# A change to a kernel

A Trainium2 kernel in raw Bass. Each change is traced through the code before it is run; then its result is given, and at the end why.

## The inputs

From the reference program:

~~~python
D_MODEL = 1024
BATCH = 1
SEQ = 512
DEPTH = 1
DEC_BATCH = 8
DEC_SEQ = 1
PAST_LEN = 4096
PAGE_SIZE = 128
HG_HEADS = 8
HG_FDIM = 64
HG_IDIM = 64
HG_W = HG_HEADS * HG_FDIM
HG_IW = HG_HEADS * HG_IDIM
RET_HEADS = 4
RET_DK = 128
RET_DV = 128
RET_QW = RET_HEADS * RET_DK
RET_VW = RET_HEADS * RET_DV
D_FF = 2816
CONV_W = 3
PLE_DIM = 256
CHUNK = 64
ROPE_BASE = 10000.0
EPS = 1e-6
IN_SPLITS = (HG_W, HG_W, HG_IW, HG_IW, RET_QW, RET_QW, RET_VW, RET_VW, D_MODEL, D_MODEL)
IN_COLS = 2 * HG_W + 2 * HG_IW + 2 * RET_QW + 2 * RET_VW + 2 * D_MODEL
kernel_name = 'hybrid_hgrn2_retention_convffn_step'
_drawn_inputs = setup_inputs
def setup_inputs(seed: int = 0) -> dict:
    key = jax.random.key(seed)
    ks = jax.random.split(key, 24)
    def nrm(k, shape, scale):
        return jax.random.normal(k, shape, jnp.float32) * scale
    def gain(k, shape):
        return 1.0 + 0.05 * jax.random.normal(k, shape, jnp.float32)
    return {
        'x_prompt': nrm(ks[0], (BATCH, SEQ, D_MODEL), 1.0),
        'x_sample': nrm(ks[1], (DEC_BATCH, DEC_SEQ, D_MODEL), 1.0),
        'state_hgrn': nrm(ks[2], (DEPTH, DEC_BATCH, HG_HEADS, HG_FDIM, HG_IDIM), 0.5),
        'state_ret': nrm(ks[3], (DEPTH, DEC_BATCH, RET_HEADS, RET_DK, RET_DV), 1.0),
        'state_conv': nrm(ks[4], (DEPTH, DEC_BATCH, CONV_W - 1, D_FF), 1.0),
        'p_prompt': nrm(ks[5], (DEPTH, BATCH, SEQ, PLE_DIM), 1.0),
        'p_sample': nrm(ks[6], (DEPTH, DEC_BATCH, DEC_SEQ, PLE_DIM), 1.0),
        'lb_logits': nrm(ks[7], (DEPTH + 1, HG_W), 0.5),
        'w_in': nrm(ks[8], (DEPTH, D_MODEL, IN_COLS), D_MODEL ** -0.5),
        'g_mix': gain(ks[9], (DEPTH, D_MODEL)),
        'g_hg_out': gain(ks[10], (DEPTH, HG_IW)),
        'g_ret_out': gain(ks[11], (DEPTH, RET_VW)),
        'w_br_hg': nrm(ks[12], (DEPTH, HG_IW, D_MODEL), HG_IW ** -0.5),
        'w_br_ret': nrm(ks[13], (DEPTH, RET_VW, D_MODEL), RET_VW ** -0.5),
        'w_out': nrm(ks[14], (DEPTH, D_MODEL, D_MODEL), D_MODEL ** -0.5),
        'g_ffn': gain(ks[15], (DEPTH, D_MODEL)),
        'w_up': nrm(ks[16], (DEPTH, D_MODEL, 2 * D_FF), D_MODEL ** -0.5),
        'conv_w': nrm(ks[17], (DEPTH, CONV_W, D_FF), CONV_W ** -0.5),
        'conv_b': nrm(ks[18], (DEPTH, D_FF), 0.01),
        'w_down': nrm(ks[19], (DEPTH, D_FF, D_MODEL), D_FF ** -0.5),
        'g_ple': gain(ks[20], (DEPTH, D_MODEL)),
        'w_ple': nrm(ks[21], (DEPTH, PLE_DIM, D_MODEL), PLE_DIM ** -0.5),
        'w_ple_gate': nrm(ks[22], (DEPTH, D_MODEL, D_MODEL), D_MODEL ** -0.5),
        'g_final': gain(ks[23], (D_MODEL,)),
    }
def setup_inputs(seed=0):
    import zlib
    import numpy as np
    out = dict(_drawn_inputs(seed))
    spreads = {}
    factors = {'g_hg_out': 3.11, 'g_ret_out': 3.579, 'conv_b': 8.0, 'g_ple': 26.488}
    for name, (base, spread) in spreads.items():
        noise = np.random.default_rng([zlib.crc32(name.encode()), seed]).standard_normal(out[name].shape)
        drawn = base * np.exp(spread * noise) if base else spread * noise
        out[name] = __import__('jax').numpy.asarray(drawn.astype(out[name].dtype))
    for name, factor in factors.items():
        out[name] = (out[name] * factor).astype(out[name].dtype)
    return out
~~~

## The kernel

This version passes the check below. Parts that the changes do not touch are left out, as marked.

~~~python
import concourse.bass as bass
from concourse import mybir
from contextlib import ExitStack
NT = 512
NS = 8
TT = NT + NS
HT = TT // 2
DM = 1024
DC = DM // 128
CH = 128
NCH = NT // CH
LV = 7
# ... lines 13 to 15 left out
EPS = 1e-6
WMAX = FC // 2 * 128
YSPLIT = 384
# ... lines 19 to 26 stand in the diff
        self.eng, self.sem, self.base, self.k, self.it, self.per = eng, sem, 0, 0, 0, 0
        self.after = after
    def loop(self, it, per):
        self.base, self.k, self.it, self.per = self.base + self.k, 0, it, per
    def end(self, rounds):
        assert self.k == self.per, (self.k, self.per)
        self.base, self.k, self.it, self.per = self.base + rounds * self.per, 0, 0, 0
# ... lines 34 to 39 left out
def hybrid_layer(nc, x_prompt, x_sample, state_hgrn, state_ret, state_conv, p_prompt, p_sample,
# ... lines 41 to 44 left out
    fp, fr, u32 = mybir.dt.float32, mybir.dt.float32r, mybir.dt.uint32
    ALU, ACT = mybir.AluOpType, mybir.ActivationFunctionType
    MUL, ADD, SUB = ALU.mult, ALU.add, ALU.subtract
# ... lines 48 to 51 left out
    wup_v, wdn_v, wpl_v, wpg_v = tiles(w_up), tiles(w_down), tiles(w_ple), tiles(w_ple_gate)
# ... lines 53 to 58 stand in the diff
        for n in shape[1:]:
# ... lines 60 to 82 left out
    ones128 = r("ones128", [128, 128])
    ones1024 = r("ones1024", [128, 128])
    vc = r("vc", [128, 136])
    lbt = r("lbt", [128, 6, 4])
    eps = r("eps", [128, 1])
    ssx = r("ssx", [128, 8])
    ot = r("ot", [128, 512])
    ident = cst[:, offs["ident"]:offs["ident"] + 128]
    blk64 = cst[:, offs["blk64"]:offs["blk64"] + 128]
    headsel = cst[:, offs["headsel"]:offs["headsel"] + 2]
# ... lines 93 to 98 left out
    gam = cst[:, offs["gam"]:offs["gam"] + 4]
    r = Region(49152, 49152 + 33280)
    xah = r("xah", [128, DC, TT], fr)
    xal = r("xal", [128, DC, TT], fr)
# ... lines 103 to 105 left out
    fT = r("fT", [128, 4, TT])
    qT = r("qT", [128, 4, TT])
    qr = r("qr", [128, 4, TT])
    G1 = r.at
    lq = [r(f"lq{i}", [128, 4, CH]) for i in range(4)]
    lk = [r(f"lk{i}", [128, 4, CH]) for i in range(4)]
# ... lines 112 to 115 left out
    v8h = r("v8h", [NS, 512])
# ... lines 117 to 119 left out
    kr = r("kr", [128, 4, TT])
    vr = r("vr", [128, NCH, 512])
    v8r = r("v8r", [NS, 512])
    grt = r("grt", [128, 4, TT])
    vst = r("vst", [128, 512])
    tl = [None] + [r(f"tl{i}", [128, 4, CH >> i]) for i in range(1, LV + 1)]
    sbd = r("sbd", [128, 4, 128])
# ... lines 127 to 135 stand in the diff
    rss = r("rss", [128, 16])
    smp = r("smp", [128, 2, NS])
    one = r("one", [128, 1])
# ... lines 139 to 151 left out
    ss = at("ss", [128, 8, 64], r.at)
    zq = [at(f"zq{i}", [128, 4, 2, CH // 2], o)
          for i, o in enumerate((T0 + 10400, r.at + 2048, r.at - 2048, T0 + 3 * TT * 4))]
    rsm = r("rsm", [128, 8, 128])
# ... lines 156 to 203 left out
    with ctx:
        def sem(name):
            return ctx.enter_context(nc.semaphore(name))
        acc = [ctx.enter_context(nc.psum_tensor(f"acc{i}", [128, 2, 512], fp)) for i in range(2)]
        lvb = ctx.enter_context(nc.psum_tensor("lvb", [128, 2, 512], fp))
        ob = ctx.enter_context(nc.psum_tensor("ob", [128, 512], fp))
        mb = ctx.enter_context(nc.psum_tensor("mb", [128, 512], fp))
# ... lines 211 to 215 left out
        lv_full = sem("lv_full")
# ... lines 217 to 219 left out
        lv_free = [sem(f"lv_free{i}") for i in range(2)]
        misc_full = sem("misc_full")
        misc_free = sem("misc_free")
# ... lines 223 to 226 left out
        set_up = sem("set_up")
# ... lines 228 to 242 left out
        prep = sem("prep")
        o_ready = sem("o_ready")
        v_full = sem("v_full")
        v_taken = sem("v_taken")
        smp_staged = sem("smp_staged")
        staged = sem("staged")
        outer_ready = sem("outer_ready")
        vst_ready = sem("vst_ready")
        sq_ready = sem("sq_ready")
# ... lines 252 to 257 stand in the diff
        ret_o = sem("ret_o")
# ... lines 259 to 294 left out
        def parts(sec, k, it, per=4):
            return it * per + (SEC[sec][1] + k)
        def tidx(sec, k, it, per=4):
            return it * (per // 2) + (SEC[sec][2] + k) // 2
        def two(ap):
# ... lines 300 to 384 left out
        def _(pe):
            def taken():
                pe.sem_inc(pe_passed, 1)
            def level(n):
                return lvb[:, n % 2, :]
            def wait_level(base, k, it, per):
                pe.wait_ge(lv_free[k % 2], it * (per // 2) + (base + k) // 2)
            def wait_misc(base, k, it, per):
                pe.wait_ge(misc_free, it * per + (base + k))
            def product(sec, k, it, slot, tile, chunks, w0, xh, xl, first=True, last=True, tper=4,
                        wait_unit=True, chunk_wait=None, into=None):
                if wait_unit:
                    pe.wait_ge(hi_ready, unit(sec, k, it) + 1)
                    pe.wait_ge(lo_ready, unit(sec, k, it) + 3)
                if first and into is None:
                    pe.wait_ge(acc_free[tile % 2], tidx(sec, tile, it, tper))
                sums = acc[tile % 2] if into is None else into
                n = len(chunks)
                for i, c in enumerate(chunks):
                    if chunk_wait:
                        chunk_wait(c)
                    w = slice((w0 + i) * 128, (w0 + i + 1) * 128)
                    for q, (wt, xx) in enumerate(((whi, xh), (whi, xl), (wlo, xh))):
                        for b in range(2):
                            mm = pe.matmul(sums[:, b, 0:HT], wt[slot][:, w],
                                           xx[:, c, b * HT:(b + 1) * HT],
                                           start=first and i == 0 and q == 0,
                                           stop=last and i == n - 1 and q == 2)
                if last or len(chunks) == FC // 2:
                    mm.then_inc(part_done, 1)
            C8 = range(DC)
# ... lines 416 to 469 left out
            for b in range(2):
                pe.wait_ge(lv_free[b], 4)
            with pe.Fori(0, 2) as it:
                for k in range(4):
                    product("V", k, it, k % 2, k, C8, 0, xah, xal)
                    if k % 2:
                        pe.wait_ge(acc_free[0], tidx("V", k - 1, it) + 1)
                        pe.wait_ge(v_taken, it * 4 + k)
                        v_transposes()
            def scores(use, it):
                levels = [l for l in (2 * use, 2 * use + 1) if l < LV]
                pe.wait_ge(zq_ready, it * LV + (levels[-1] + 1))
                pe.wait_ge(merged, it * MERGES + (2 * use + 1))
                taken()
                if use == 3:
                    for c in range(4):
# ... lines 486 to 493 stand in the diff
                between()
                product("B", k, it, k % 2, k, range(4, 8), 4, xah, xal, first=False, wait_unit=False)
            with pe.Fori(0, 4) as it:
                def first_scores():
                    pe.wait_ge(v_taken, it * 2 + 9)
# ... lines 499 to 529 stand in the diff
                mm.then_inc(o_ready, 1)
                for h in range(8):
                    mm = pe.matmul(mb[64 * (h % 2):64 * (h % 2) + 64, (h // 2) * 64:(h // 2 + 1) * 64],
                                   khat[:, h * 64:(h + 1) * 64], vst[:, h * 64:(h + 1) * 64],
                                   start=True, stop=True)
# ... lines 535 to 546 stand in the diff
                        mm = pe.matmul(mb[64 * h2:64 * h2 + 64, b:b + 1], ss[:, b, :], qz[:, h2, b:b + 1],
                                       start=True, stop=True)
                mm.then_inc(misc_full, 1)
            pe.wait_ge(v_taken, 17)
            with pe.Fori(0, 4) as it:
# ... lines 552 to 572 stand in the diff
                    out = ob[:, h * 128:(h + 1) * 128]
# ... lines 574 to 603 stand in the diff
            pe.wait_ge(ah_lo, 17)
            with pe.Fori(0, 2) as it:
                for k in range(4):
                    product("D", k, it, k % 2, 2 * k, range(4), 0, ahh, ahl, tper=8)
                    product("D", k, it, k % 2, 2 * k + 1, range(4), 4, arh, arl, tper=8, wait_unit=False)
# ... lines 609 to 697 left out
        def _(act):
# ... lines 699 to 701 left out
            def taken():
                act.sem_inc(act_passed, 1)
# ... lines 704 to 709 left out
            def ahead(sec, k, it, nxt=None):
                if k < 2:
                    hi(sec, k + 2, it)
                elif nxt is None:
                    hi(sec, k - 2, it + 1)
                else:
                    hi(nxt, k - 2, 0)
# ... lines 717 to 749 left out
            with act.Fori(0, 2) as it:
                for k in range(4):
# ... lines 752 to 756 left out
                    else:
# ... lines 758 to 764 left out
                        act.activation(v8h[:, cols], lvb[0:NS, 1, 0:128], ACT.Copy).then_inc(v_taken, 1)
            def chunk(t, c):
                return t[:, :, bass.ds(c * CH, CH)]
            def branch_hi(t, it, n):
                act.wait_ge(a_done, it + (n + 1))
                taken()
                act.activation(chunk(t, it), m4(ot[:]), ACT.Copy).then_inc(ah_hi, 1)
            def pad_queries(l, it):
                act.wait_ge(prep, it * 8 + (l + 1))
                if l >= 4:
                    act.wait_ge(sc_full, it * LV + (l - 3))
                taken()
                hb = 1 << l
                for p in range(2):
                    rows = slice(64 * p, 64 * p + 64)
                    src = lq[l % 4][rows].rearrange("k c (b two h) -> k c b two h", two=2, h=hb)[:, :, :, 1, :]
                    dst = zq[l % 4][rows, :, p, :].rearrange("k c (b h) -> k c b h", h=hb)
# ... lines 782 to 796 stand in the diff
                for k, scale in ((0, 1.0), (1, KSCALE)):
                    done("B", k, it)
                    ahead("B", k, it)
                    act.wait_ge(rot_done, it * 2 + (k + 1))
                    for a, b in ((0, 64), (64, 0)):
# ... lines 802 to 825 stand in the diff
                act.activation(vr[:, :, bass.ds(it * 128, 128)], m4(lvb[:, 0, :]), ACT.Copy).then_inc(v_taken, 1)
# ... lines 827 to 851 stand in the diff
                        for i, t in enumerate((ahh, arh)):
                            act.activation(t[:, it, NT:TT], smp[:, i], ACT.Copy).then_inc(smp_hi, 1)
                    done("C", k, it)
                    ahead("C", k, it)
# ... lines 856 to 869 stand in the diff
            for h2 in range(2):
                act.dma_start(hg_prompt[0, 0].rearrange("(c two) k v -> two k c v", two=2)[h2],
                              state(h2)).then_inc(stored, 16)
# ... lines 873 to 878 left out
            with act.Fori(0, 2) as it:
                for k in range(4):
# ... lines 881 to 884 left out
                    act.activation(xah[:, it * 4 + k, :], m1[:], ACT.Copy).then_inc(mix_hi, 1)
            for j in range(2):
                act.wait_ge(p_full, j + 1)
                act.activation(pxh[:, j, 0:NT], lvb[:, j, :], ACT.Copy).then_inc(p_hi, 1)
# ... lines 889 to 974 left out
        def _(dve):
            def taken():
                dve.sem_inc(dve_passed, 1)
# ... lines 978 to 988 left out
            def ahead(sec, k, it, nxt=None):
                if k < 2:
                    lo(sec, k + 2, it)
                elif nxt is None:
                    lo(sec, k - 2, it + 1)
                else:
                    lo(nxt, k - 2, 0)
# ... lines 996 to 1038 left out
            for it in range(2):
                for k in range(4):
# ... lines 1041 to 1045 left out
                    if k % 2 == 0:
                        dve.wait_ge(sig_ready, it * 2 + (k // 2 + 1))
                        dve.tensor_tensor(two(qT[:, j, :]), ps2(0), two(sg[k // 2][:]), MUL).then_inc(acc_free[0], 1)
                    else:
                        dve.wait_ge(acc_free[1], tidx("A", k, it) + 1)
                        dve.tensor_scalar(fT[:, j, :], sgf[:], lbt[:, 4, bass.ds(it * 2 + k // 2, 1)],
                                          lbt[:, 3, bass.ds(it * 2 + k // 2, 1)], MUL, ADD).then_inc(f_done, 1)
            with dve.Fori(0, 2) as it:
                for k in range(4):
                    done("V", k, it)
                    ahead("V", k, it)
                    if k % 2:
                        dve.wait_ge(sig_ready, it * 2 + (k // 2 + 5))
                        dve.scalar_tensor_tensor(two(ghg[:, it * 2 + k // 2, :]), ps2(1),
                                                 vc[:, bass.ds(it * 2 + (40 + k // 2), 1)],
# ... lines 1061 to 1067 stand in the diff
                    dve.wait_ge(merged, it * MERGES + (n + 1))
                    taken()
                    if n == LV:
                        dve.copy_predicated(
                            sfull[:], ident.bitcast(u32).unsqueeze(1).broadcast_to([128, 8, CH]),
                            lvb[:, 1, 0:8].unsqueeze(2).broadcast_to([128, 8, CH])).then_inc(merged, 1)
# ... lines 1074 to 1076 left out
                    on = msk[:, n * 64:(n + 1) * 64].rearrange("s (b h) -> s b h", h=hb).unsqueeze(1)\
                        .broadcast_to([128, 8, 64 // hb, hb])
                    src = lvb[:, n % 2, :].rearrange("s (e b h) -> s e b h", e=8, h=hb)
                    dve.copy_predicated(dst[:, :, :, 1, :], on, src).then_inc(merged, 1)
            def rotate(dst, k, it):
                step(dve.tensor_tensor(xs[k][:], xs[k][:], sinT, MUL))
                dve.wait_ge(acc_free[k], tidx("B", k, it) + 1)
# ... lines 1084 to 1098 stand in the diff
                dve.tensor_tensor(ot[:], ob[:], rs[:], MUL).then_inc(o_free, 1)
                dve.wait_ge(o_free, it + (n + 2))
                dve.tensor_tensor(m4(ot[:]), m4(ot[:]), chunk(gate, it), MUL).then_inc(a_done, 1)
            def branch_lo(t_lo, t_hi, it, n):
# ... lines 1103 to 1111 stand in the diff
                ahead("B", 0, it)
                dve.wait_ge(swapped, it * 4 + 2)
                dve.tensor_tensor(two(qr[:, it, :]), ps2(0), two(cosT), MUL).then_inc(acc_free[0], 1)
                rotate(qr[:, it, :], 0, it)
                merge(2, it)
                done("B", 1, it)
                ahead("B", 1, it)
                dve.wait_ge(swapped, it * 4 + 4)
                dve.scalar_tensor_tensor(two(kr[:, it, :]), ps2(1), KSCALE, two(cosT), MUL,
                                         MUL).then_inc(acc_free[1], 1)
# ... lines 1122 to 1131 stand in the diff
                dve.wait_ge(prep, it * 8 + 8)
# ... lines 1133 to 1152 stand in the diff
            step.end(4)
# ... lines 1154 to 1166 stand in the diff
                done("C", 1, it)
# ... lines 1168 to 1195 stand in the diff
                taken()
                dve.tensor_tensor(smp[:, 0], cols[0], rss[:, 0:8], MUL)
                dve.tensor_tensor(smp[:, 1], cols[1], rss[:, 8:16], MUL).then_inc(smp_done, 1)
                for i, (t_lo, t_hi) in enumerate(((ahl, ahh), (arl, arh))):
                    dve.wait_ge(smp_hi, it * 2 + (i + 1))
                    taken()
                    dve.tensor_tensor(t_lo[:, it, NT:TT], smp[:, i], t_hi[:, it, NT:TT].bitcast(fp),
                                      SUB).then_inc(ah_lo, 1)
# ... lines 1204 to 1206 left out
            with dve.Fori(0, 2) as it:
                for k in range(4):
                    done("D", 2 * k, it, 8)
                    dve.wait_ge(mix_lo, it * 4 + (k + 1))
                    dve.tensor_tensor(two(m1[:]), ps2(0), two(gab[:, it * 4 + k, :]), MUL).then_inc(acc_free[0], 1)
# ... lines 1212 to 1327 left out
            dve.wait_ge(lv_free[0], L_Y // 2 + 4)
            dve.wait_ge(lv_full, L_Y + 8)
            for i in range(5):
                n = 128 if i < 4 else NS
                if i < 4:
                    last, from_sbuf = lvb[:, 1, i * 128:(i + 1) * 128], 896
                else:
                    last, from_sbuf = ob[0:NS, :], 512
                dve.tensor_scalar(ytok[0:n, i, YSPLIT:from_sbuf], ytok[0:n, i, YSPLIT:from_sbuf], rt[0:n, i:i + 1],
                                  None, MUL)
                dve.tensor_scalar(ytok[0:n, i, from_sbuf:], last, rt[0:n, i:i + 1], None, MUL).then_inc(y_scaled[1], 1)
        @block.gpsimd
        def _(pool):
            def taken():
                pool.sem_inc(pool_passed, 1)
# ... lines 1343 to 1349 stand in the diff
                pool.tensor_scalar(xnr[:, i, :], xtok[:, i, :], ssx[:, i:i + 1], None, MUL).then_inc(x_norm, 1)
            pool.wait_ge(const_loaded, 32)
            def chunk(t, c):
                return t[:, :, bass.ds(c * CH, CH)]
            def first_level(c):
                step(pool.tensor_tensor(lk[0][:], one[:].unsqueeze(2).broadcast_to([128, 4, CH]), chunk(fT, c), SUB))
                pool.tensor_tensor(lq[0][:], chunk(qT, c), chunk(fT, c), MUL)
                pool.tensor_tensor(qk[:], chunk(qT, c), lk[0][:], MUL).then_inc(prep, 1)
            def next_level(l, c=None):
                hb = 1 << (l - 1)
                def halves(t):
                    return t[:].rearrange("p c (b two h) -> p c b two h", two=2, h=hb)
# ... lines 1362 to 1366 left out
                def decays(i):
                    if hb == 1:
                        return t0[:, :, :, i]
                    return t0.rearrange("p c b two -> p (c b) two")[:, :, i:i + 1]\
                        .broadcast_to([128, 4 * (CH // (2 * hb)), hb])
                pool.tensor_copy(pick(q1, 0), pick(q0, 0))
                pool.tensor_copy(pick(k1, 1), pick(k0, 1))
# ... lines 1374 to 1389 stand in the diff
            first_level(0)
            for l in range(1, 4):
# ... lines 1392 to 1406 stand in the diff
                    first_level(it + 1)
                    for l in range(1, 4):
                        pool.wait_ge(prep, it * 8 + (8 + l))
                        if l == 3:
                            pool.wait_ge(o_ready, it + 1)
# ... lines 1412 to 1418 stand in the diff
            pool.wait_ge(rot_done, 9)
            pool.wait_ge(v_taken, 17)
# ... lines 1421 to 1433 stand in the diff
                step(pool.tensor_tensor(sqt[:], hT[:, j, :], hT[:, j, :], MUL))
                pool.tensor_tensor(ssq[:], ssq[:], sqt[:], ADD).then_inc(ssq_ready, 1)
            pool.wait_ge(acc_free[0], tidx("E", 0, 0) + 1)
            step(pool.memset(ssq[:], 0.0))
            with pool.Fori(0, 2) as it:
# ... lines 1439 to 1444 left out
            with pool.Fori(0, 11) as it:
                for k in range(2):
                    pool.wait_ge(acc_free[0], tidx("F", 2 * k, it) + 1)
                    taken()
                    pool.tensor_copy(cs[:, it * 2 + k, :], ab[k][:, NT:TT + 2]).then_inc(cs_ready, 1)
# ... lines 1450 to 1490 left out
    offs, at = {}, 0
# ... lines 1492 to 1518 left out
        args.append(nc.dram_tensor(name, a.shape, _mybir.dt.from_np(a.dtype), kind="ExternalInput").ap())
# ... lines 1520 to 1524 left out
~~~

## The check

Each version is built for the chip and then run in the instruction-level simulator with its race detector on. The run must end, and the outputs must be finite and agree with the reference within bounds. A version can fail by a data race, a semaphore race, a deadlock, NaN or inf, wrong values, a read of memory that it has not written, or a refusal by the build. The simulator fills memory that was never written with NaN and refuses most reads of bytes that still belong to an earlier tile. The race detector takes semaphore waits and drains, with what follows from them, as order. Queue order serves between TensorE's matmuls and transposes, except in the row-tile case below; on another engine it does not order a compute instruction's write after an earlier compute instruction's read, whatever the distance. It also counts as data races, when nothing orders them, two engines on one PSUM bank and 32-partition quadrant, reads included; two matmuls from different row tiles of one tiling mode into one bank and quadrant; and two Pool instructions in which different Q7 cores both read or both write the same 16 partitions, the cores being counted from each operand's start partition. A wait on an engine's compute instruction covers its earlier compute instructions. Most reads of SBUF or PSUM bytes last written under another tensor's name are refused, padding included.

## Change 1, to the kernel above

~~~diff
--- before.py
+++ after.py
@@ -19,8 +19,8 @@
 SEC = dict(A=(0, 0, 2), V=(8, 8, 10), B=(16, 16, 18), C=(32, 32, 34), D=(48, 48, 50), E=(56, 64, 66),
            F=(64, 72, 74), G=(108, 116, 118), H=(124, 132, 126))
 SIZE = dict(A=1024, V=1024, B=1024, C=1024, D=1024, E=1024, F=1024, G=WMAX, H=1280)
-M_B, M_C, M_F, M_G = 3, 27, 47, 48
-L_C, L_F, L_S, L_H, L_Y = 8, 24, 26, 32, 34
+M_B, M_C, M_F, M_G = 3, 19, 35, 36
+L_C, L_F, L_S, L_H, L_Y = 8, 16, 18, 24, 26
 MERGES = LV + 1
 class Steps:
     def __init__(self, eng, sem, after=None):
@@ -53,6 +53,7 @@
     COL = {n: i for n, i in zip(("hq", "hf", "hi", "hg", "rq", "rk", "rv", "rg"), range(0, 32, 4))}
     COL.update(ga=32, gb=40)
     xt_dram = nc.dram_tensor("x_transposed", [128, DC, TT], fp).ap()
+    vs_dram = nc.dram_tensor("sample_values", [2, NS, 512], fp).ap()
     base = (nc.sbuf_base + 31) // 32 * 32
     def at(name, shape, off, dt=fp):
         size = 4
@@ -127,9 +128,7 @@
     qz = r("qz", [128, 2, NS])
     sq = r("sq", [128, 512])
     rs = r("rs", [128, 512])
-    vblk = r("vblk", [NS, 1024])
-    k8 = r("k8", [NS, 128])
-    fs8 = r("fs8", [128, 8])
+    vb = r("vb", [128, 1024])
     ks8 = r("ks8", [128, 8])
     qs8 = r("qs8", [128, 8])
     sqs = r("sqs", [128, 16])
@@ -252,6 +251,10 @@
         o_free = sem("o_free")
         a_done = sem("a_done")
         ss_loaded = sem("ss_loaded")
+        vs_stored = sem("vs_stored")
+        vb_loaded = sem("vb_loaded")
+        ss_ready = sem("ss_ready")
+        rsm_ready = sem("rsm_ready")
         ss_stored = sem("ss_stored")
         rsm_loaded = sem("rsm_loaded")
         rsm_stored = sem("rsm_stored")
@@ -486,8 +489,14 @@
                         pe.matmul(lvb[:, 1, 2 * c:2 + 2 * c], qk[:, c, :], headsel, start=True, stop=True)
                 for l in levels:
                     for c in range(4):
-                        mm = pe.matmul(lvb[:, l % 2, c * 128:(c + 1) * 128], lk[l % 4][:, c, :],
-                                       zq[l % 4][:, c].rearrange("k two t -> k (two t)"), start=True, stop=True)
+                        out = lvb[:, l % 2, c * 128:(c + 1) * 128].rearrange("s (two t) -> s two t", two=2)
+                        if l == LV - 1:
+                            mm = pe.matmul(out[0:64], lk[l % 4][:, c, 0:64], zq[l % 4][:, c], start=True, stop=True)
+                            continue
+                        for r in range(2):
+                            mm = pe.matmul(out[64 * r:64 * r + 64, :, 32 * r:32 * r + 32],
+                                           lk[l % 4][:, c, 64 * r:64 * r + 64],
+                                           zq[l % 4][:, c, :, 32 * r:32 * r + 32], start=True, stop=True)
                     mm.then_inc(sc_full, 1)
             def halves(k, it, between):
                 product("B", k, it, k % 2, k, range(4), 0, xah, xal, last=False)
@@ -499,31 +508,20 @@
                     scores(0, it)
                 halves(0, it, first_scores)
                 scores(1, it)
-                pe.wait_ge(smp_staged, it + 1)
-                wait_misc(M_B, 0, it, 6)
-                pe.transpose(mb[0:NS, 0:128], ks8[:], ident).then_inc(misc_full, 1)
                 halves(1, it, lambda: scores(2, it))
                 scores(3, it)
                 pe.wait_ge(prep, it * 8 + 8)
-                wait_misc(M_B, 1, it, 6)
+                wait_misc(M_B, 0, it, 4)
                 for c in range(4):
                     mm = pe.transpose(mb[:, c * 128:(c + 1) * 128], lk[3][:, c, :], ident)
                 mm.then_inc(misc_full, 1)
-                def sample_outer():
-                    pe.wait_ge(outer_ready, it + 1)
-                    wait_misc(M_B, 2, it, 6)
-                    taken()
-                    for h2 in range(2):
-                        mm = pe.matmul(mb[64 * h2:64 * h2 + 64, :], k8[:, 64 * h2:64 * h2 + 64],
-                                       vblk[:, 512 * h2:512 * h2 + 512], start=True, stop=True)
-                    mm.then_inc(misc_full, 1)
-                halves(2, it, sample_outer)
+                product("B", 2, it, 0, 2, C8, 0, xah, xal)
                 pe.wait_ge(o_free, it + 1)
                 for c in range(4):
                     pe.matmul(ob[:, c * 128:(c + 1) * 128], sbd[:, c, :], lq[3][:, c, :], start=c == 0, stop=False)
                 pe.wait_ge(merged, it * MERGES + (MERGES + 1))
                 pe.wait_ge(vst_ready, it + 1)
-                wait_misc(M_B, 3, it, 6)
+                wait_misc(M_B, 1, it, 4)
                 for h in range(8):
                     mm = pe.matmul(ob[64 * (h % 2):64 * (h % 2) + 64, (h // 2) * 128:(h // 2 + 1) * 128],
                                    vst[:, h * 64:(h + 1) * 64], sfull[:, h, :], start=False, stop=h >= 6)
@@ -535,12 +533,14 @@
                 mm.then_inc(misc_full, 1)
                 def head_squares():
                     pe.wait_ge(sq_ready, it + 1)
-                    wait_misc(M_B, 4, it, 6)
+                    wait_misc(M_B, 2, it, 4)
                     pe.matmul(mb[:], blk64, sq[:], start=True, stop=True).then_inc(misc_full, 1)
                     pe.wait_ge(acc_free[0], tidx("B", 2, it) + 1)
                     v_transposes()
                 halves(3, it, head_squares)
-                wait_misc(M_B, 5, it, 6)
+                wait_misc(M_B, 3, it, 4)
+                pe.wait_ge(smp_staged, it + 1)
+                pe.wait_ge(ss_ready, it + 1)
                 taken()
                 for b in range(NS):
                     for h2 in range(2):
@@ -552,21 +552,18 @@
                 product("C", 0, it, 0, 0, C8, 0, xah, xal)
                 pe.wait_ge(staged, it * 2 + 1)
                 pe.wait_ge(vst_ready, it + 5)
-                wait_level(L_C, 0, it, 4)
+                wait_level(L_C, 0, it, 2)
                 for h in range(4):
                     mm = pe.matmul(level(0)[:, h * 128:(h + 1) * 128], kst[:, h, :], qst[:, h, :],
                                    start=True, stop=True)
                 mm.then_inc(lv_full, 1)
-                wait_level(L_C, 1, it, 4)
+                wait_level(L_C, 1, it, 2)
                 for h in range(4):
                     mm = pe.transpose(level(1)[:, h * 128:(h + 1) * 128], kst[:, h, :], ident)
                 mm.then_inc(lv_full, 1)
-                pe.wait_ge(smp_staged, it + 5)
-                wait_misc(M_C, 0, it, 5)
-                pe.transpose(mb[0:NS, 0:128], ks8[:], ident).then_inc(misc_full, 1)
                 product("C", 1, it, 1, 1, C8, 0, xah, xal)
                 for b in range(2):
-                    pe.wait_ge(lv_free[b], it * 2 + L_C // 2 + 1)
+                    pe.wait_ge(lv_free[b], it + L_C // 2 + 1)
                 pe.wait_ge(o_free, it + 5)
                 pe.wait_ge(staged, it * 2 + 2)
                 for h in range(4):
@@ -574,30 +571,25 @@
                     pe.matmul(out, vst[:, h * 128:(h + 1) * 128], prb[:, h, :], start=True, stop=False)
                     mm = pe.matmul(out, rst[:, h, :], qd[:, h, :], start=False, stop=True)
                 mm.then_inc(ret_o, 1)
-                wait_misc(M_C, 1, it, 5)
+                wait_misc(M_C, 0, it, 4)
                 for h in range(4):
                     mm = pe.matmul(mb[:, h * 128:(h + 1) * 128], ktk[:, h * 128:(h + 1) * 128],
                                    vst[:, h * 128:(h + 1) * 128], start=True, stop=True)
                 mm.then_inc(misc_full, 1)
-                pe.wait_ge(outer_ready, it + 5)
-                for b in range(2):
-                    wait_level(L_C, 2 + b, it, 4)
-                    pe.matmul(level(b), k8[:], vblk[:, 512 * b:512 * b + 512],
-                              start=True, stop=True).then_inc(lv_full, 1)
                 product("C", 2, it, 0, 2, range(4), 0, xah, xal, last=False)
                 pe.wait_ge(sq_ready, it + 5)
-                wait_misc(M_C, 2, it, 5)
+                wait_misc(M_C, 1, it, 4)
                 pe.matmul(mb[:], ones128[:], sq[:], start=True, stop=True).then_inc(misc_full, 1)
                 product("C", 2, it, 0, 2, range(4, 8), 4, xah, xal, first=False, wait_unit=False)
-                wait_misc(M_C, 3, it, 5)
-                for b in range(2):
-                    pe.wait_ge(lv_free[b], it * 2 + L_C // 2 + 2)
+                wait_misc(M_C, 2, it, 4)
+                pe.wait_ge(smp_staged, it + 5)
+                pe.wait_ge(rsm_ready, it + 1)
                 for b in range(NS):
                     mm = pe.matmul(mb[:, b:b + 1], rsm[:, b, :], qs8[:, b:b + 1], start=True, stop=True)
                 mm.then_inc(misc_full, 1)
                 product("C", 3, it, 1, 3, range(5), 0, xah, xal, last=False)
                 pe.wait_ge(smp_sq, it + 1)
-                wait_misc(M_C, 4, it, 5)
+                wait_misc(M_C, 3, it, 4)
                 pe.matmul(mb[:, 0:8], blk64, sqs[:, 0:8], start=True, stop=True)
                 pe.matmul(mb[:, 8:16], ones128[:], sqs[:, 8:16], start=True, stop=True).then_inc(misc_full, 1)
                 product("C", 3, it, 1, 3, range(5, 8), 5, xah, xal, first=False, wait_unit=False)
@@ -782,15 +774,16 @@
                     ins = act.activation(dst, src, ACT.Copy)
                 ins.then_inc(zq_ready, 1)
             act.wait_ge(v_taken, 9)
-            act.wait_ge(set_up, 8)
-            with act.Fori(0, 4) as it:
-                for l in range(4):
-                    pad_queries(l, it)
-                act.wait_ge(misc_full, it * 6 + (M_B - 2))
+            act.dma_start(vs_dram[0], v8h[:]).then_inc(vs_stored, 16)
+            act.wait_ge(set_up, 7)
+            for l in range(4):
+                pad_queries(l, 0)
+            def hgrn_chunk(it, last=False):
+                act.wait_ge(misc_full, it * 4 + (M_B - 2))
                 taken()
                 act.activation(vst[:], vhg[:, it, :], ACT.Copy).then_inc(vst_ready, 1)
                 act.wait_ge(ss_stored, it * 16 + 16)
-                act.wait_ge(misc_full, it * 6 + M_B)
+                act.wait_ge(misc_full, it * 4 + M_B)
                 taken()
                 act.dma_start(ss[:], state_hgrn[0].rearrange("b (c two) k v -> (two k) c b v", two=2)[:, it])\
                     .then_inc(ss_loaded, 16)
@@ -802,24 +795,27 @@
                         act.activation(two(xs[k][a:a + 64, :]), ps2(k, b, b + 64), ACT.Copy,
                                        scale=scale).then_inc(swapped, 1)
                     if k == 0:
-                        act.wait_ge(misc_full, it * 6 + (M_B + 1))
-                        act.activation(k8[:], mb[0:NS, 0:128], ACT.Copy).then_inc(misc_free, 1)
+                        act.wait_ge(vs_stored, 16)
+                        for h2 in range(2):
+                            v = vs_dram[0, :, bass.ds(it * 128 + 64 * h2, 64)]
+                            act.dma_start(vb[64 * h2:64 * h2 + 64, 0:512].rearrange("k (b v) -> k b v", b=NS),
+                                          v.unsqueeze(0).broadcast_to([64, NS, 64])).then_inc(vb_loaded, 16)
                         for l in range(4, LV):
                             pad_queries(l, it)
                     else:
-                        act.wait_ge(misc_full, it * 6 + (M_B + 2))
+                        act.wait_ge(misc_full, it * 4 + (M_B + 1))
                         act.activation(khat[:], mb[:], ACT.Copy).then_inc(misc_free, 1)
                 done("B", 2, it)
-                ahead("B", 2, it)
+                ahead("B", 2, it, "C" if last else None)
                 act.wait_ge(v_full, it * 2 + 9)
                 act.activation(two(hiT[:]), ps2(2), ACT.Copy).then_inc(acc_free[0], 1)
-                act.wait_ge(misc_free, it * 6 + (M_B + 3))
+                act.wait_ge(ss_ready, it + 1)
                 taken()
                 act.dma_start(hg_sample[0].rearrange("b (c two) k v -> (two k) c b v", two=2)[:, it], ss[:])\
                     .then_inc(ss_stored, 16)
                 act.wait_ge(o_ready, it + 1)
                 act.activation(sq[:], ob[:], ACT.Square).then_inc(sq_ready, 1)
-                act.wait_ge(misc_full, it * 6 + (M_B + 5))
+                act.wait_ge(misc_full, it * 4 + (M_B + 3))
                 act.activation(rs[:], mb[:], ACT.Sqrt, bias=eps[:]).then_inc(misc_free, 1)
                 act.wait_ge(v_full, it * 2 + 10)
                 taken()
@@ -827,25 +823,32 @@
                 act.wait_ge(v_full, it * 2 + 11)
                 taken()
                 act.activation(v8r[:, bass.ds(it * 128, 128)], lvb[0:NS, 1, 0:128], ACT.Copy).then_inc(v_taken, 1)
+                if not last:
+                    for l in range(4):
+                        pad_queries(l, it + 1)
                 done("B", 3, it)
-                ahead("B", 3, it)
+                ahead("B", 3, it, "C" if last else None)
                 act.activation(two(sg[1][:]), ps2(3), ACT.Sigmoid).then_inc(sig_ready, 1)
                 branch_hi(ahh, it, 0)
+            with act.Fori(0, 3) as it:
+                hgrn_chunk(it)
+            hgrn_chunk(3, last=True)
             act.wait_ge(rot_done, 9)
             act.wait_ge(v_taken, 17)
+            act.dma_start(vs_dram[1], v8r[:]).then_inc(vs_stored, 16)
             with act.Fori(0, 4) as it:
-                act.wait_ge(misc_full, it * 5 + (M_C - 3))
+                act.wait_ge(misc_full, it * 4 + (M_C - 3))
                 taken()
                 act.activation(kst[:], chunk(kr, it), ACT.Copy)
                 act.activation(vst[:], vr[:, it, :], ACT.Copy).then_inc(vst_ready, 1)
                 act.wait_ge(rsm_stored, it * 16 + 16)
-                act.wait_ge(misc_full, it * 5 + M_C)
+                act.wait_ge(misc_full, it * 4 + M_C)
                 taken()
                 act.dma_start(rsm[:], state_ret[0].rearrange("b h d v -> h d b v")[it]).then_inc(rsm_loaded, 16)
                 for k in range(4):
                     if k == 3:
                         branch_hi(arh, it, 4)
-                        act.wait_ge(misc_full, it * 5 + (M_C + 5))
+                        act.wait_ge(misc_full, it * 4 + (M_C + 4))
                         act.activation(rss[:], mb[:, 0:16], ACT.Sqrt, bias=eps[:]).then_inc(misc_free, 1)
                         act.wait_ge(smp_done, it + 1)
                         taken()
@@ -856,14 +859,16 @@
                     act.activation(two(gab[:, it * 2 + (k // 2 + DC * (k % 2)), :]), ps2(k),
                                    ACT.Sigmoid).then_inc(acc_free[k % 2], 1)
                     if k == 0:
-                        act.wait_ge(misc_full, it * 5 + (M_C + 1))
-                        act.activation(k8[:], mb[0:NS, 0:128], ACT.Copy).then_inc(misc_free, 1)
+                        act.wait_ge(vs_stored, 32)
+                        act.dma_start(vb[:].rearrange("k (b v) -> k b v", b=NS),
+                                      vs_dram[1, :, bass.ds(it * 128, 128)].unsqueeze(0)
+                                      .broadcast_to([128, NS, 128])).then_inc(vb_loaded, 32)
                     if k == 1:
                         act.wait_ge(ret_o, it + 1)
                         act.activation(sq[:], ob[:], ACT.Square).then_inc(sq_ready, 1)
-                        act.wait_ge(misc_full, it * 5 + (M_C + 3))
+                        act.wait_ge(misc_full, it * 4 + (M_C + 2))
                         act.activation(rs[:], mb[:], ACT.Sqrt, bias=eps[:]).then_inc(misc_free, 1)
-                        act.wait_ge(lv_free[1], it * 2 + (L_C // 2 + 2))
+                        act.wait_ge(rsm_ready, it + 1)
                         taken()
                         act.dma_start(ret_sample[0].rearrange("b h d v -> h d b v")[it], rsm[:])\
                             .then_inc(rsm_stored, 16)
@@ -1061,7 +1066,7 @@
                                                  two(sg[1][:]), MUL, MUL).then_inc(acc_free[1], 1)
             dve.wait_ge(const_loaded, 32)
             dve.wait_ge(xt_stored, 16)
-            dve.wait_ge(set_up, 8)
+            dve.wait_ge(set_up, 7)
             def merge(use, it):
                 for n in (2 * use, 2 * use + 1):
                     dve.wait_ge(sc_full, it * LV + min(n + 1, LV))
@@ -1084,15 +1089,6 @@
                 dve.tensor_tensor(dst, dst, xs[k][:], ADD).then_inc(rot_done, 1)
             def chunk(t, c):
                 return t[:, :, bass.ds(c * CH, CH)]
-            def stage_samples(k, q, it, f):
-                if f:
-                    step(dve.tensor_copy(fs8[:], fT[:, it, NT:TT]))
-                    dve.tensor_scalar(ks8[:], fs8[:], -1.0, 1.0, MUL, ADD)
-                    dve.tensor_copy(qz[0:64, 0, :], q[0:64, it, NT:TT])
-                    dve.tensor_copy(qz[64:128, 1, :], q[64:128, it, NT:TT]).then_inc(smp_staged, 1)
-                else:
-                    dve.tensor_copy(ks8[:], k[:, it, NT:TT])
-                    dve.tensor_copy(qs8[:], q[:, it, NT:TT]).then_inc(smp_staged, 1)
             def gate_outputs(gate, it, n, per=1):
                 step(dve.reciprocal(rs[:], rs[:]))
                 dve.wait_ge(ah_lo, it * per + (n + 1))
@@ -1103,9 +1099,7 @@
                 dve.wait_ge(ah_hi, it + (n + 1))
                 dve.tensor_tensor(chunk(t_lo, it), m4(ot[:]), chunk(t_hi, it).bitcast(fp), SUB).then_inc(ah_lo, 1)
             with dve.Fori(0, 4) as it:
-                step.loop(it, 7)
-                dve.wait_ge(misc_free, it * 6 + M_B)
-                stage_samples(None, qT, it, True)
+                step.loop(it, 6)
                 merge(0, it)
                 merge(1, it)
                 done("B", 0, it)
@@ -1122,10 +1116,10 @@
                 merge(3, it)
                 rotate(kr[:, it, :], 1, it)
                 dve.wait_ge(ss_loaded, it * 16 + 16)
-                step(dve.tensor_tensor(ss[:], ss[:], fs8[:].unsqueeze(2).broadcast_to([128, NS, 64]), MUL))
-                dve.wait_ge(misc_full, it * 6 + (M_B + 3))
-                dve.tensor_tensor(ss[:], ss[:], mb[:].rearrange("p (b v) -> p b v", b=NS),
-                                  ADD).then_inc(misc_free, 1)
+                step(dve.tensor_tensor(ss[:], ss[:], fT[:, it, NT:TT].unsqueeze(2).broadcast_to([128, NS, 64]), MUL))
+                dve.wait_ge(outer_ready, it + 1)
+                dve.tensor_tensor(ss[:], ss[:], vb[:, 0:512].rearrange("p (b v) -> p b v", b=NS),
+                                  ADD).then_inc(ss_ready, 1)
                 done("B", 2, it)
                 ahead("B", 2, it)
                 dve.wait_ge(o_ready, it + 1)
@@ -1133,20 +1127,20 @@
                 for h2 in range(2):
                     mine = slice(64 * h2, 64 * h2 + 64)
                     step(dve.tensor_tensor(state(h2), state(h2), tl[LV][mine].broadcast_to([64, 4, 64]), MUL))
-                dve.wait_ge(misc_full, it * 6 + (M_B + 4))
+                dve.wait_ge(misc_full, it * 4 + (M_B + 2))
                 for h2 in range(2):
                     mine = slice(64 * h2, 64 * h2 + 64)
                     grown = dve.tensor_tensor(state(h2), state(h2),
                                               mb[mine, 0:256].rearrange("p (c v) -> p c v", c=4), ADD)
                 grown.then_inc(misc_free, 1)
-                dve.wait_ge(misc_free, it * 6 + (M_B + 5))
+                dve.wait_ge(misc_free, it * 4 + (M_B + 3))
                 gate_outputs(ghg, it, 0)
                 done("B", 3, it)
                 ahead("B", 3, it)
                 dve.wait_ge(sig_ready, it + 9)
                 dve.scalar_tensor_tensor(two(grt[:, it, :]), ps2(3), vc[:, bass.ds(it + 44, 1)],
                                          two(sg[1][:]), MUL, MUL).then_inc(acc_free[1], 1)
-                dve.wait_ge(misc_full, it * 6 + (M_B + 6))
+                dve.wait_ge(misc_full, it * 4 + (M_B + 4))
                 taken()
                 dve.tensor_copy(qT[:, it, NT:TT], mb[:, 0:NS]).then_inc(misc_free, 1)
                 branch_lo(ahl, ahh, it, 0)
@@ -1154,13 +1148,11 @@
             dve.wait_ge(misc_free, M_C)
             with dve.Fori(0, 4) as it:
                 step.loop(it, 4)
-                dve.wait_ge(misc_free, it * 5 + M_C)
-                stage_samples(kr, qr, it, False)
                 done("C", 0, it)
-                dve.wait_ge(lv_full, it * 4 + (L_C + 1))
+                dve.wait_ge(lv_full, it * 2 + (L_C + 1))
                 dve.tensor_tensor(prb[:].rearrange("s h t -> s (h t)"), lvb[:, 0, :], decay,
                                   MUL).then_inc(lv_free[0], 1)
-                dve.wait_ge(lv_full, it * 4 + (L_C + 2))
+                dve.wait_ge(lv_full, it * 2 + (L_C + 2))
                 dve.tensor_tensor(m4(ktk[:]), m4(lvb[:, 1, :]), kdec.unsqueeze(2).broadcast_to([128, 4, 128]),
                                   MUL).then_inc(lv_free[1], 1)
                 ahead("C", 0, it)
@@ -1168,28 +1160,26 @@
                 ahead("C", 1, it)
                 dve.wait_ge(ret_o, it + 1)
                 step(dve.tensor_tensor(rst[:], rst[:], g128.unsqueeze(2).broadcast_to([128, 4, 128]), MUL))
-                dve.wait_ge(misc_full, it * 5 + (M_C + 2))
+                dve.wait_ge(misc_full, it * 4 + (M_C + 1))
                 dve.tensor_tensor(rst[:], rst[:], m4(mb[:]), ADD).then_inc(misc_free, 1)
                 dve.wait_ge(rsm_loaded, it * 16 + 16)
-                for b in range(2):
-                    dve.wait_ge(lv_full, it * 4 + (L_C + 3 + b))
-                    part4 = rsm[:, 4 * b:4 * b + 4, :].rearrange("p b v -> p (b v)")
-                    dve.scalar_tensor_tensor(part4, part4, gam[:, bass.ds(it, 1)], lvb[:, b, :], MUL,
-                                             ADD).then_inc(lv_free[b], 1)
-                dve.wait_ge(misc_free, it * 5 + (M_C + 3))
+                dve.wait_ge(outer_ready, it + 5)
+                grown = rsm[:].rearrange("p b v -> p (b v)")
+                dve.scalar_tensor_tensor(grown, grown, gam[:, bass.ds(it, 1)], vb[:], MUL, ADD).then_inc(rsm_ready, 1)
+                dve.wait_ge(misc_free, it * 4 + (M_C + 2))
                 gate_outputs(grt, it, 4, per=3)
                 done("C", 2, it)
                 ahead("C", 2, it)
-                dve.wait_ge(misc_full, it * 5 + (M_C + 4))
+                dve.wait_ge(misc_full, it * 4 + (M_C + 3))
                 taken()
                 dve.tensor_copy(qr[:, it, NT:TT], mb[:, 0:NS]).then_inc(misc_free, 1)
-                dve.wait_ge(misc_free, it * 5 + (M_C + 4))
+                dve.wait_ge(misc_free, it * 4 + (M_C + 3))
                 taken()
                 cols = qT[:, it, NT:TT], qr[:, it, NT:TT]
                 dve.tensor_tensor(sqs[:, 0:8], cols[0], cols[0], MUL)
                 dve.tensor_tensor(sqs[:, 8:16], cols[1], cols[1], MUL).then_inc(smp_sq, 1)
                 branch_lo(arl, arh, it, 4)
-                dve.wait_ge(misc_free, it * 5 + (M_C + 5))
+                dve.wait_ge(misc_free, it * 4 + (M_C + 4))
                 step(dve.reciprocal(rss[:], rss[:]))
                 dve.tensor_tensor(rss[:, 0:8], rss[:, 0:8], ghg[:, it, NT:TT], MUL)
                 step(dve.tensor_tensor(rss[:, 8:16], rss[:, 8:16], grt[:, it, NT:TT], MUL))
@@ -1343,7 +1333,7 @@
             step = Steps(pool, pool_s, taken)
             for first in (act_ready, ssq_ready):
                 pool.sem_inc(first, 1)
-            for t, v in ((ones128, 1.0 / 128), (ones1024, 1.0 / DM), (eps, EPS), (ssx, 1.0), (sbd, 0.0), (qz, 0.0), (one, 1.0)):
+            for t, v in ((ones128, 1.0 / 128), (ones1024, 1.0 / DM), (eps, EPS), (ssx, 1.0), (sbd, 0.0), (one, 1.0)):
                 pool.memset(t[:], v).then_inc(set_up, 1)
             for i in range(NCH):
                 pool.wait_ge(x_scale, i + 2)
@@ -1374,16 +1364,13 @@
                 pool.tensor_tensor(pick(q1, 1), pick(q0, 1), decays(0), MUL)
                 pool.tensor_tensor(pick(k1, 0), pick(k0, 0), decays(1), MUL)
                 pool.tensor_tensor(tl[l][:], t0[:, :, :, 0], t0[:, :, :, 1], MUL).then_inc(prep, 1)
-            def outer_values(src, it, groups):
-                g, w = groups, 128 // groups
-                out = vblk[:].rearrange("p (g b v) -> p g b v", g=g, b=NS)
-                v = src[:, bass.ds(it * 128, 128)].rearrange("p (g v) -> p g v", g=g).unsqueeze(2)\
-                    .broadcast_to([NS, g, NS, w])
-                d = ident[0:NS, 0:NS].unsqueeze(1).unsqueeze(3).broadcast_to([NS, g, NS, w])
-                return pool.tensor_tensor(out, v, d, MUL)
+            def outer(k, w, n):
+                pool.wait_ge(vb_loaded, n)
+                v = vb[:, 0:NS * w].rearrange("k (b v) -> k b v", b=NS)
+                pool.tensor_tensor(v, v, k.unsqueeze(2).broadcast_to([128, NS, w]), MUL).then_inc(outer_ready, 1)
             pool.wait_ge(acc_free[0], 5)
             pool.wait_ge(f_done, 5)
-            pool.wait_ge(set_up, 7)
+            pool.wait_ge(set_up, 6)
             for z in zq:
                 pool.memset(z[:], 0.0)
             pool.memset(sfull[:], 0.0).then_inc(set_up, 1)
@@ -1392,15 +1379,17 @@
                 pool.wait_ge(prep, l)
                 next_level(l, 0)
             def hgrn(it, last=False):
-                pool.wait_ge(v_taken, 9)
-                pool.wait_ge(misc_free, it * 6 + M_B)
-                taken()
-                outer_values(v8h, it, 2).then_inc(outer_ready, 1)
                 for l in range(4, LV + 1):
                     pool.wait_ge(prep, it * 8 + l)
                     pool.wait_ge(sc_full, it * LV + (l - 3))
                     taken()
                     next_level(l)
+                pool.wait_ge(misc_free, it * 4 + M_B)
+                taken()
+                pool.tensor_tensor(qz[:], qT[:, it, NT:TT].unsqueeze(1).broadcast_to([128, 2, NS]),
+                                   headsel.unsqueeze(2).broadcast_to([128, 2, NS]), MUL).then_inc(smp_staged, 1)
+                step(pool.tensor_tensor(ks8[:], one[:].broadcast_to([128, NS]), fT[:, it, NT:TT], SUB))
+                outer(ks8[:], 64, it * 32 + 32)
                 if not last:
                     pool.wait_ge(sc_full, it * LV + LV)
                     taken()
@@ -1412,7 +1401,7 @@
                         taken()
                         next_level(l, it + 1)
             with pool.Fori(0, 3) as it:
-                step.loop(it, 1)
+                step.loop(it, 2)
                 hgrn(it)
             step.end(3)
             hgrn(3, last=True)
@@ -1421,13 +1410,14 @@
             pool.wait_ge(sc_full, 4 * LV)
             pool.memset(rst[:], 0.0)
             with pool.Fori(0, 4) as it:
-                pool.wait_ge(misc_free, it * 5 + M_C)
+                pool.wait_ge(misc_free, it * 4 + M_C)
                 taken()
                 pool.tensor_copy(qst[:], chunk(qr, it)).then_inc(staged, 1)
                 pool.wait_ge(staged, it * 2 + 1)
                 taken()
                 pool.tensor_tensor(qd[:], qst[:], m4(qdec), MUL).then_inc(staged, 1)
-                outer_values(v8r, it, 1).then_inc(outer_ready, 1)
+                pool.tensor_copy(qs8[:], qr[:, it, NT:TT]).then_inc(smp_staged, 1)
+                outer(kr[:, it, NT:TT], 128, it * 32 + (4 * 32 + 32))
             def squares(j, n):
                 pool.wait_ge(ssq_ready, j + (n + 1))
                 taken()
~~~

### Trace

1. Hunks, in order.
 - M_C, M_F, M_G, L_F to L_Y renumbered.
 - `vs_dram` [2, 8, 512] added. `vb` [128, 1024] replaces `vblk`, `k8`, `fs8`.
 - New semaphores `vs_stored`, `vb_loaded`, `ss_ready`, `rsm_ready`.
 - PE `scores` now writes only diagonal 64x(2x32) blocks of each score tile in `lvb` for l ≤ 5, and `out[0:64]` for l = 6. PE loses the sample transposes and outer products, so `mb` uses become 4 per trip in B and C, and `lvb` uses become 2 per C trip.
 - ACT stores `v8h`/`v8r` to DRAM, loads `vb` broadcast, moves `pad_queries` 0 to 3 earlier, and peels trip 3.
 - DVE drops `stage_samples` and reads `fT` and `vb`.
 - Pool drops the `qz` memset (`set_up` 8 to 7) and writes `qz`, `ks8`, `qs8` and `vb`.

2. Constants. B full increments per trip: k transposes, state product, head squares, sample outputs = 4. From M_B = 3, M_C = 3+16 = 19. C: state product, squares, sample outputs, sample squares = 4, so M_F = 35, and M_G = 36. L_F = 8+4*2 = 16; L_S, L_H, L_Y keep their distances of 2, 6, 2. All agree with the diff.

3. `mb` consumers in B. ACT `khat` waits M_B+1, DVE `grown` M_B+2, ACT `rs` M_B+3, DVE `qT` M_B+4, each freeing once, and PE waits with indices 0 to 3. C: DVE `rst` +1, ACT `rs` +2, DVE `qr` +3, ACT `rss` +4. For the `vst` overwrite, `it * 4 + (M_B - 2)` at it=1 is 5, the count after B's second use in trip 0, its reader. In C, M_C-3 at it=1 is 4+16 = 20, the first C use, again the reader. At C trip 0 the value 16 is below B's trip 3 reader at 17, but ACT already waited for `misc_full` 3*4+6 = 18 before `rs`. Closed.

4. `lvb` in C. Each trip frees each bank once. `wait_level(L_C, 0, it, 2)` gives it+4 and the later wait it+5, so both banks are read before the `prb` and `ktk` users. Trip 3: 7 and 8. Entering C, PE waits `v_taken` 17, past the last bank read. Closed.

5. Do the diagonal blocks cover every masked score? At level l, hb = 2^l, and compressed query t belongs to block t//hb, whose keys lie in the first half of the same 2*hb token block. For l ≤ 5, keys 0..63 meet only t 0..31 and keys 64..127 meet t 32..63, the two `r` blocks. For l = 6, keys 0..63 meet all 64 queries, as `out[0:64]` gives. Shapes: [64,2,32] against [128,2,32], then [64,2,64] against [128,2,64]. Output starts 0 or 64 are legal column tiles, and K stays 128, so there are no differing row tiles.

6. Does `merge` then read unwritten PSUM? It reads whole banks through `src`, and off-diagonal elements carry earlier data. Bank 0 is wholly read at B's v takes, though the first fill comes earlier. The eight uses before L_C, four per bank (`pe.wait_ge(lv_free[b], 4)`), are in left-out lines; DC = 8 uses on 512-column banks fits full-bank x transposes. The Trainium skill says `first_mm` clears bits, not data. Mask-off values are not copied. Nothing printed contradicts a prior fill; a small doubt remains.

7. `vs_dram`. ACT waits `v_taken` 9, then stores `v8h`; `vs_stored` 16 precedes the broadcast read. The second store comes after B's waits for 16 have passed on the same queue, and 32 is waited before reading row 1. No mixing.

8. `vb_loaded`. B issues two DMAs of 16 each, and Pool waits it*32+32: 32, 64, 128 at trips 0, 1, 3. Both must be complete to reach it. The next pair is issued after ACT's `ss_ready` it+1, which follows DVE's add, which follows `outer_ready`, which follows Pool's wait. C uses one DMA with increment 32. Is it legal? The Trainium skill (DMA: Bandwidth & Descriptors) says a larger multiple of 16 is completed by the sequencer adding the excess, so the full count still means landed. Waits: 160 to 256 for C trips. Reuse of `vb` in C follows `rsm_ready` it+1. Closed.

9. Values. B partition 64*h2+k receives values at it*128+64*h2, laid out (b v), times 1-f[k,b]; `ss` is (two k) b v. C: kr[k,b] times v, 128 wide, plus gam*rsm. These match the old outer products.

10. Pool rewrites `ks8` and `qz`; is the earlier read ordered? `misc_free` it*4+M_B at trip 1 is 7, DVE's copy after PE's sample outputs, which waited `smp_staged` and `ss_ready`; the latter follows `outer_ready`, hence Pool's own `ks8` read. `qs8` is likewise behind it*4+M_C. `ks8` to `outer` is through `step`. DVE overwrites the sample columns of `qT` and `qr` only after PE's outputs, hence after Pool's reads. `headsel` is loaded. Operands are SBUF, as Pool needs.

11. `ss` and `rsm`. Loading waits for `misc_full` (PE's read) and the stored count; DVE reads after loading; the stores follow `ss_ready` and `rsm_ready`. `rsm` shares bytes with `ss`; who raises `rsm_stored` to 16 initially is left out, and that wait is unchanged.

12. Steps counters. DVE B loses the `fs8` step: 7 to 6. DVE C keeps 4. Pool B gains the `ks8` step: 1 to 2. `set_up`: six memsets, wait 6, then the seventh, wait 7. The asserts should hold.

13. Moved pads. Do they overwrite `zq` still being read? `pad_queries(l, it + 1)` waits `prep` (it+1)*8+l+1; `first_level(it+1)` ran after `sc_full` it*7+7, past all score matmuls. `zq_ready` stays 7 per trip in order. For the peeled trip, `hi("C", 0, 0)` is unit 32, the same as B unit 16+16.

14. Deadlock? ACT's pads need Pool level 3, which needs `o_ready` it+1, issued by PE before head squares. Pool's `outer` needs `vb_loaded`, issued by ACT at k == 0 after B0, and `sc_full` up to it*7+4, none of which needs B2. DVE's wait for `outer_ready` precedes B2 but follows all merges; PE's B2 weights come from `ahead` at k = 0. PE's `ss_ready` wait comes after B3. In C, `outer` needs only earlier frees, and ACT waits `rsm_ready` at k == 1 after supplying C3's weights. No cycle.

15. Removed waits. DVE's `misc_free` at loop tops guarded its staging writes; `prb` and `ktk` rewrites remain behind `lv_full` of the next trip, after PE's reads in queue order.

16. Space shrinks by 4096+512+32-4096 = 544 bytes. `vb` begins where `vblk` did, but covers 128 partitions instead of 8; its first write comes after B0. Lines 139 to 151, which place `ss` and `zq`, are left out.

17. Weighing: no printed fault appears. The riskiest access is the in-place `vb` product and its DMA refill, closed by `ss_ready` and `rsm_ready`; the partial `lvb` read rests on unseen fills. The forecast is a pass.

Verdict before the run: it passes the check (chance of passing: 77 in 100).

### Result

The version passed the check.

## Why change 1 passed

A near version failed with a data race:

~~~text
RaceCondition: Serialization hazard (Pool instruction with Q7 core 4 reading SBUF partitions 64-79 then Pool instruction with Q7 core 0 reading SBUF partitions 64-79): the earlier instruction is Pool instruction #59 and engine Pool is only synchronized with Pool instructions through #54 when the current instruction issues; two Q7 cores both reading, or both writing, the same 16 SBUF partitions at the same time can corrupt data and hang the Pool engine (seen on trn2 hardware). Make the Pool engine wait for the earlier instruction's completion before it issues the current one.
Earlier instruction:
[cut]
~~~

From that version to this one:

~~~diff
--- before.py
+++ after.py
@@ -776,5 +776,5 @@
             act.wait_ge(v_taken, 9)
             act.dma_start(vs_dram[0], v8h[:]).then_inc(vs_stored, 16)
-            act.wait_ge(set_up, 8)
+            act.wait_ge(set_up, 7)
             for l in range(4):
                 pad_queries(l, 0)
@@ -1067,5 +1067,5 @@
             dve.wait_ge(const_loaded, 32)
             dve.wait_ge(xt_stored, 16)
-            dve.wait_ge(set_up, 8)
+            dve.wait_ge(set_up, 7)
             def merge(use, it):
                 for n in (2 * use, 2 * use + 1):
@@ -1334,5 +1334,5 @@
             for first in (act_ready, ssq_ready):
                 pool.sem_inc(first, 1)
-            for t, v in ((ones128, 1.0 / 128), (ones1024, 1.0 / DM), (eps, EPS), (ssx, 1.0), (sbd, 0.0), (qz, 0.0), (one, 1.0)):
+            for t, v in ((ones128, 1.0 / 128), (ones1024, 1.0 / DM), (eps, EPS), (ssx, 1.0), (sbd, 0.0), (one, 1.0)):
                 pool.memset(t[:], v).then_inc(set_up, 1)
             for i in range(NCH):
@@ -1371,5 +1371,5 @@
             pool.wait_ge(acc_free[0], 5)
             pool.wait_ge(f_done, 5)
-            pool.wait_ge(set_up, 7)
+            pool.wait_ge(set_up, 6)
             for z in zq:
                 pool.memset(z[:], 0.0)
@@ -1387,7 +1387,7 @@
                 pool.wait_ge(misc_free, it * 4 + M_B)
                 taken()
-                pool.tensor_copy(qz[0:64, 0, :], qT[0:64, it, NT:TT])
-                pool.tensor_copy(qz[64:128, 1, :], qT[64:128, it, NT:TT]).then_inc(smp_staged, 1)
-                step(pool.tensor_scalar(ks8[:], fT[:, it, NT:TT], -1.0, 1.0, MUL, ADD))
+                pool.tensor_tensor(qz[:], qT[:, it, NT:TT].unsqueeze(1).broadcast_to([128, 2, NS]),
+                                   headsel.unsqueeze(2).broadcast_to([128, 2, NS]), MUL).then_inc(smp_staged, 1)
+                step(pool.tensor_tensor(ks8[:], one[:].broadcast_to([128, NS]), fT[:, it, NT:TT], SUB))
                 outer(ks8[:], 64, it * 32 + 32)
                 if not last:
~~~

The weak place is Pool's staging of `qz` from `qT`. The near version used `pool.tensor_copy(qz[64:128, 1, :], qT[64:128, it, NT:TT])`. With cores counted from the operand's start partition, core 0 reads partitions 64-79 there, while in a full-height Pool instruction core 4 reads them. The message names exactly that pair: core 4 in #59, then core 0, with Pool synchronized only through #54. Instruction #59 is likely one of the `next_level` operations just before. The wait between, `pool.wait_ge(misc_free, it * 4 + M_B)`, needs only 3 on the first trip, a count reached before B's first `mb` use, so it waits for none of the Pool instructions just before it.

This version writes `pool.tensor_tensor(qz[:], qT[:, it, NT:TT]...` times `headsel`, with every operand starting at partition 0. Each core keeps its own 16 partitions, so overlapping neighbours cannot put two cores on one group. `headsel` presumably zeroes the other half, its data being left out, which also makes the dropped `qz` memset unnecessary; `set_up` counts 6 and 7 match. The deciding rule comes from the message and the stated check; the GPSIMD page adds that consecutive Pool instructions are no barrier between cores. In the kernel before the change, DVE did this staging, and no printed Pool operand starts at 64 there.

On a chip. No chip run of this version is shown, and a pass in the simulator leaves that open.

The trace in hindsight. The forecast was right, but the trace never tested the place where the near version broke. Step 10 looked at the new Pool operands only with "Operands are SBUF, as Pool needs", not at start partitions and Q7 cores. Step 14 is false in "In C, `outer` needs only earlier frees": it also waits `vb_loaded`, 160 on C's first trip, from a DMA that ACT issues at `k == 0`; no cycle follows. The other printed counts hold on recount. Steps 6, 11 and 16 rested on left-out lines. The pass settles, for the simulator, the doubt about the partly written `lvb`, the `rsm_stored` start and the placement.

To carry over. When staging moves to Pool, check the start partition of each operand against neighbouring Pool instructions: a half-height slice starting at 64 shifts the Q7 cores, and without a wait on the earlier Pool instruction two cores can read the same 16 partitions.
